# A change to a kernel

A Trainium2 kernel in Tile for eight cores. Each change is traced through the code before it is run; then its result is given, and at the end why.

## The inputs

From the reference program:

~~~python
D_MODEL = 1024
BATCH = 1
SEQ = 512
DEPTH = 2
GRID_W = 64
CTX_LEN = 256
EPS = 1e-6
N_Q_HEADS = 8
N_KV_HEADS = 2
HEAD_DIM = 64
Q_PER_KV = N_Q_HEADS // N_KV_HEADS
ATTN_WIDTH = N_Q_HEADS * HEAD_DIM
KV_WIDTH = N_KV_HEADS * HEAD_DIM
Q_BLOCK = 128
ROPE_THETA = 10000.0
POOL_WINDOWS = (2, 4, 8, 16)
POOL_GROUP = 128
POOL_WIDTH = POOL_GROUP * len(POOL_WINDOWS)
SG_GROUPS = 4
SG_GROUP_WIDTH = 128
SG_CHUNK = 128
SG_WIDTH = SG_GROUPS * SG_GROUP_WIDTH
CONV_WIDTH = 512
CONV_K = 3
EVEN_IN = ATTN_WIDTH + 2 * KV_WIDTH + POOL_WIDTH
ODD_IN = 2 * SG_WIDTH + 3 * CONV_WIDTH
MIX_WIDTH = ATTN_WIDTH + POOL_WIDTH
N_GROUPS = 4
EXPERTS_PER_GROUP = 4
N_EXPERTS = N_GROUPS * EXPERTS_PER_GROUP
TOP_K = 2
D_EXPERT = 256
kernel_name = 'hybrid_diffusion_attn_pool_sgmlp_conv_hmoe'
~~~

The reference program's inputs, by name, type and shape, before any split over the cores:

~~~text
x: bfloat16 [1, 512, 1024]
c: bfloat16 [1, 1024]
ctx: bfloat16 [1, 256, 1024]
c_ctx: bfloat16 [1024]
mod_w: bfloat16 [2, 1024, 6144]
mod_b: bfloat16 [2, 6144]
norm1_g: bfloat16 [2, 1024]
norm2_g: bfloat16 [2, 1024]
even_w_in: bfloat16 [1, 1024, 1280]
q_gain: bfloat16 [1, 64]
k_gain: bfloat16 [1, 64]
pool_w: bfloat16 [1, 4, 128, 128]
pool_scale: bfloat16 [1, 512]
even_w_out: bfloat16 [1, 1024, 1024]
odd_w_in: bfloat16 [1, 1024, 2560]
sg_gain: bfloat16 [1, 4, 128]
sg_w: bfloat16 [1, 4, 128, 128]
sg_b: bfloat16 [1, 4, 128]
conv_w: bfloat16 [1, 3, 1, 512]
odd_w_out: bfloat16 [1, 1024, 1024]
router_g_w: bfloat16 [2, 1024, 4]
router_g_b: bfloat16 [2, 4]
router_e_w: bfloat16 [2, 1024, 16]
router_e_b: bfloat16 [2, 16]
w_gate: bfloat16 [2, 16, 1024, 256]
w_up: bfloat16 [2, 16, 1024, 256]
w_down: bfloat16 [2, 16, 256, 1024]
~~~

## The kernel

This version passes the check below. Parts that the changes do not touch are left out, as marked.

~~~python
import numpy as np
import ml_dtypes
import concourse.bass as bass
from concourse import mybir
from concourse.kernels.custom_comms import mesh
AF = mybir.ActivationFunctionType
ALU = mybir.AluOpType
AX = mybir.AxisListType
BF = mybir.dt.bfloat16
F32 = mybir.dt.float32
G = [list(range(8))]
EPS = 1e-6
LNEXP = "natural_log_exp_and_others"
SILU = "silu_and_others"
def input_shard_spec():
    r = ("core_a", "core_b", "hbm")
    return {
        "ctx": (None, r, None),
        "w_gate": (None, r, None, None),
        "w_up": (None, r, None, None),
        "w_down": (None, r, None, None),
    }
def _consts():
    ident = np.eye(128)
# ... lines 25 to 60 left out
def kernel(tc, ins, outs):
    nc = tc.nc
    V, S, P, T, SY = nc.vector, nc.scalar, nc.gpsimd, nc.tensor, nc.sync
# ... lines 64 to 70 left out
    def sb(name, bufs=1):
        cm = tc.sbuf_pool(name=name, bufs=bufs)
        return cm
    with sb("main") as mp, nc.allow_low_precision("bf16 intermediates"), nc.allow_non_contiguous_dma("small tables"):
        S.preload_act_table_set(LNEXP)
        pid = SY.partition_id()
        pidA = S.partition_id()
        pidV = V.partition_id()
        def tile(shape, dt, name, bufs=None):
            if name[:2] in ("e0", "e1"):
                name = "e" + name[2:]
            return mp.tile(shape, dt, name=name, tag=name, **({} if bufs is None else {"bufs": bufs}))
        ET = mybir.EngineType
        sp_order = tc.manual_schedule(engines={ET.SP, ET.PE, ET.Activation, ET.DVE})
        sp_order.__enter__()
        chain = []
        DEPTH = 5
        RING = 13
        gates = {}
        pending_gate = []
        def gate(name):
            pending_gate.append(name)
        def open_gate(name, inst):
            for i in gates.get(name, ()):
                tc.add_manual_dep(i, inst.ins.name, mybir.DependencyInfo(mybir.DependencyClass.Sync, mybir.DependencyReason.DATA), reason="weights behind an exchange")
        def wload(out_ap, in_ap):
            i = SY.dma_start(out=out_ap, in_=in_ap).ins
            if len(chain) >= DEPTH:
                tc.add_manual_dep(i, chain[-DEPTH].name, mybir.DependencyInfo(mybir.DependencyClass.Sync, mybir.DependencyReason.DATA), reason="bounded DMA queue")
            chain.append(i)
            while pending_gate:
                gates.setdefault(pending_gate.pop(), []).append(i)
        def wload_k(out_t, in_ap, n=2):
            src = in_ap.rearrange("(k p) n -> p k n", p=128)
            for k in range(0, 8, n):
                wload(out_t[:, k : k + n, :], src[:, k : k + n, :])
        def wslot(name, k=8):
            return mp.tile([128, k, 4096 // k], BF, name=name, tag="wring", bufs=RING)
# ... lines 109 to 112 left out
        def bank(tag, shape, dt, name):
            return pspool.tile(shape, dt, name=name, tag=tag)
        def pair(tag, name):
            return pspool.tile([128, 2, 512], F32, name=name, tag=tag)
        def warm(n, cols=256, tag="W"):
            wt = bank(tag, [128, 512], F32, "warm")
            for _ in range(2 * n):
                T.matmul(wt[:, 0:cols], lhsT=wz[:, 0:128], rhs=wz[:, 0:cols], start=True, stop=True)
        warm(7)
        xr = mp.tile([112, 1024], BF, name="xr", tag="e_yr0")
        S.dma_start(out=xr[0:64, :], in_=ins["x"][0, bass.ds(pidA * 64, 64), :])
        S.dma_start(out=xr[64:96, :], in_=ins["ctx"][0])
        S.dma_start(out=xr[96:104, :], in_=ins["x"][0, bass.ds(((pidA + 1) % 8) * 64, 8), :])
        S.dma_start(out=xr[104:112, :], in_=ins["x"][0, bass.ds(((pidA + 7) % 8) * 64 + 56, 8), :])
# ... lines 127 to 129 left out
        P.dma_start(out=vt3a[0:16, :], in_=ins["norm1_g"].rearrange("l (k p) -> (l k) p", p=128))
        P.dma_start(out=vt2[:], in_=ins["mod_b"].rearrange("l (k p) -> (l k) p", p=128))
        for i, nm in ((0, "q_gain"), (1, "k_gain")):
            P.dma_start(out=vt3a[16 + i : 17 + i, :].rearrange("a (h d) -> a h d", h=2), in_=ins[nm][0:1, :].unsqueeze(1).to_broadcast([1, 2, 64]))
        P.dma_start(out=vt3b[0:16, :], in_=ins["norm2_g"].rearrange("l (k p) -> (l k) p", p=128))
        P.dma_start(out=vt3b[16:20, :], in_=ins["pool_scale"].rearrange("l (k p) -> (l k) p", p=128))
        P.dma_start(out=vt3b[20:32, :], in_=ins["conv_w"][0, :, 0, :].rearrange("w (k p) -> (w k) p", p=128))
# ... lines 137 to 141 left out
        ident, bd, rotm, ones_d, emat, ones = (cb[:, 128 * i : 128 * (i + 1)] for i in range(6))
        mwA = mp.tile([128, 8, 256], BF, name="mwA", tag="e_hT")
# ... lines 144 to 153 left out
        wp = wslot("wp")
# ... lines 155 to 159 left out
        mwB = wslot("mwB")
# ... lines 161 to 167 left out
        for hf in range(2):
            wload(wo0a[64 * hf : 64 * hf + 64, :, :], wo[256 * hf : 256 * hf + 256, :].rearrange("(k p) n -> p k n", p=64))
        wo0 = [wo0a[:, i, :] for i in range(4)] + [wo0p[:, i, :] for i in range(4)]
# ... lines 171 to 173 left out
        def load_router(l):
            SY.dma_start(out=rw[:, l, :, 0:4], in_=ins["router_g_w"][l].rearrange("(k p) n -> p k n", p=128))
            SY.dma_start(out=rw[:, l, :, 4:20], in_=ins["router_e_w"][l].rearrange("(k p) n -> p k n", p=128))
            SY.dma_start(out=rb[:, l, 0:4], in_=ins["router_g_b"][l : l + 1, :])
            SY.dma_start(out=rb[:, l, 4:20], in_=ins["router_e_b"][l : l + 1, :])
        load_router(0)
        SY.dma_start(out=sel[:].rearrange("p a b -> p (a b)"), in_=sel_d[bass.ds(pid, 1), :, :].rearrange("a p n -> (a p) n"))
        wg, wu, wd = [], [], []
        def load_moe(l):
            g, u, d = wslot(f"wg{l}", 16), wslot(f"wu{l}", 16), wslot(f"wd{l}", 4)
            def load_down():
                for e in range(2):
                    for m in range(2):
                        wload(d[:, 2 * e + m, :], ins["w_down"][l, e, 128 * m : 128 * m + 128, :])
            for e in range(2):
                if e == 1:
                    if l == 1:
                        load_down()
                    gate(f"t{l}")
                for t_, nm in ((g, "w_gate"), (u, "w_up")):
                    src = ins[nm][l, e].rearrange("(k p) n -> p k n", p=128)
                    for k in (0, 4):
                        wload(t_[:, 8 * e + k : 8 * e + k + 4, :], src[:, k : k + 4, :])
            if l == 0:
                load_down()
            wg.append(g[:].rearrange("p (e k) n -> p e k n", e=2))
            wu.append(u[:].rearrange("p (e k) n -> p e k n", e=2))
            wd.append(d[:].rearrange("p (e m) n -> p e m n", e=2))
        load_moe(0)
        mwL = []
        for hf in range(2):
            t_ = mp.tile([128, 8, 384], BF, name=f"mwL{hf}", tag="wring", bufs=RING)
            wload_k(t_, ins["mod_w"][1, :, bass.ds(pid * 768 + 384 * hf, 384)], 4)
            mwL.append(t_)
        sgw = tile([64, 4, 128], BF, "sgw")
        SY.dma_start(out=sgw[:], in_=ins["sg_w"][0, :, bass.ds((pid % 2) * 64, 64), :].rearrange("g p q -> p g q"))
        sgb = tile([1, 4, 64], BF, "sgb")
        SY.dma_start(out=sgb[:], in_=ins["sg_b"][0:1, :, bass.ds((pid % 2) * 64, 64)])
        sgg = tile([64, 512], BF, "sgg")
        SY.dma_start(out=sgg[:], in_=ins["sg_gain"][0:1].rearrange("a g c -> a (g c)").to_broadcast([64, 512]))
        w1 = ins["odd_w_in"][0]
        wi1 = {}
        for lo in (512, 1024, 2048, 0, 1536):
            wi1[lo] = wslot(f"wi1_{lo}")
            if lo == 0:
                for q in range(4):
                    gate(f"a2a0{q}")
                    wload(wi1[lo][:, 2 * q : 2 * q + 2, :], w1[256 * q : 256 * q + 256, lo : lo + 512].rearrange("(k p) n -> p k n", p=128))
            else:
                wload_k(wi1[lo], w1[:, lo : lo + 512])
        wo1 = []
        for hf in range(2):
            t_ = wslot(f"wo1_{hf}", 4)
            for j in range(4):
                wload(t_[:, j, :], ins["odd_w_out"][0, 512 * hf + 128 * j : 512 * hf + 128 * j + 128, :])
                wo1.append(t_[:, j, :])
        gate("vn")
        load_router(1)
        load_moe(1)
# ... lines 233 to 236 left out
        zr = tile([128, 10, 4, 2], F32, "zr")
# ... lines 238 to 244 left out
        rcv = {"B": tile([128, 8, 4], F32, "rcvB"), "L": tile([128, 8, 6], F32, "rcvL")}
        cc_open = []
        def cc_begin(outs_, n):
            if cc_open:
                cc_open.pop().__exit__(None, None, None)
            cm = tc.collective(replica_groups=G, shared_outs=outs_, sems=n)
            cc = cm.__enter__()
            cc_open.append(cm)
            return cc, list(cc.sems)
        def xch(ccs, out_ap, in_ap, pattern="R P f -> S P R f", a2a=False):
            cc, free = ccs
            sem = free.pop(0)
            kw = {"rearrange" if a2a else "repeat": pattern}
            inc = cc.remote_dma_broadcast_einops(out_ap, in_ap, remote_sem=sem, **kw)
            cc.wait_inc(sem, inc, acquire=[out_ap])
        ccA = cc_begin([mAr[:], kvall[:], rcv["B"][:]], 3)
        def rsqrt(out_ap, in_ap, tmp_ap):
            S.activation(out=tmp_ap, in_=in_ap, func=AF.Ln, bias=epst[0 : in_ap.shape[0], :])
            S.activation(out=out_ap, in_=tmp_ap, func=AF.Exp, scale=-0.5)
        def bt(ap, n=8):
            return ap.unsqueeze(2).to_broadcast([128, n, 64])
        xT = tile([128, 8, 64], F32, "xT")
        mix0 = tile([128, 8, 64], BF, "mix0")
        mod1 = tile([128, 2, 16], F32, "mod1")
        mB = tile([128, 32], F32, "mB")
        mL = tile([128, 48], F32, "mL")
# ... lines 271 to 275 left out
        V.tensor_copy(out=ct[:], in_=pst[:])
        ce = tile([128, 16], F32, "ce")
        S.activation(out=ce[:], in_=ct[:], func=AF.Exp, scale=-1.0)
        V.tensor_scalar_add(out=ce[:], in0=ce[:], scalar1=1.0)
        V.reciprocal(out=ce[:], in_=ce[:])
        sc = tile([128, 16], BF, "sc")
        V.tensor_mul(out=sc[:], in0=ct[:], in1=ce[:])
        scv = sc[:].rearrange("p (v k) -> p k v", v=2)
        xn = mp.tile([112, 1024], BF, name="xn", tag="e_yr1")
        ss = tile([112, 1], F32, "ss")
        S.activation(out=xn[:], in_=xr[:], func=AF.Square, scale=1.0 / 32.0, accum_out=ss[:])
# ... lines 287 to 302 left out
        V.tensor_copy(out=vb[:], in_=psv2[:])
        T.transpose(psv3[:], vt3a[:], ident[0:18, 0:18])
        V.tensor_copy(out=vc[:, 0:16], in_=psv3[:, 0:16])
        V.tensor_copy(out=vc[:, 32:34], in_=psv3[:, 16:18])
# ... lines 307 to 309 left out
        S.copy(out=xT[:], in_=pxr[:])
        V.tensor_scalar_mul(out=xn[:], in0=xr[:], scalar1=rs[:])
        warm(2)
        pxo = bank("d2", [128, 8, 64], BF, "pxo")
        pxc = bank("s2", [128, 4, 32], BF, "pxc")
        pxd = bank("d0", [128, 4, 32], BF, "pxd")
        pxh = bank("W", [128, 8, 16], BF, "pxh")
        for k in range(8):
            T.transpose(pxo[:, k, :], xn[0:64, 128 * k : 128 * k + 128], ident[0:64, 0:64])
        for k in range(8):
            T.transpose((pxc if k < 4 else pxd)[:, k % 4, :], xn[64:96, 128 * k : 128 * k + 128], ident[64:96, 64:96])
        for k in range(8):
            T.transpose(pxh[:, k, :], xn[96:112, 128 * k : 128 * k + 128], ident[96:112, 96:112])
        V.tensor_add(out=mod1[:], in0=mAr[:].rearrange("p r (t v) -> p v (r t)", v=2), in1=vb[:, 0:16].unsqueeze(1).to_broadcast([128, 2, 16]))
        V.scalar_tensor_tensor(out=mod1[:, :, 8:16], in0=mod1[:, :, 8:16], scalar=1.0, in1=vc[:, 0:8].unsqueeze(1).to_broadcast([128, 2, 8]), op0=ALU.add, op1=ALU.mult)
        aO = tile([128, 8, 64], BF, "aO")
        aCs, aCd = tile([128, 4, 32], BF, "aCs"), tile([128, 4, 32], BF, "aCd")
        aC = [(aCs if k < 4 else aCd)[:, k % 4, :] for k in range(8)]
        aH = tile([128, 8, 16], BF, "aH")
        aO32 = mp.tile([128, 8, 64], F32, name="aO32", tag="o_tmp")
        for lo in (0, 4):
            c = slice(lo, lo + 4)
            V.tensor_mul(out=aO32[:, c], in0=pxo[:, c], in1=bt(mod1[:, 0, 8 + lo : 12 + lo], 4))
        for lo, eng in ((0, P), (4, V)):
            c = slice(lo, lo + 4)
            eng.tensor_add(out=aO[:, c], in0=aO32[:, c], in1=bt(mod1[:, 0, lo : lo + 4], 4))
        for k in range(4):
            S.activation(out=aCs[:, k, :], in_=pxc[:, k, :], func=AF.Identity, scale=mod1[:, 1, 8 + k : 9 + k], bias=mod1[:, 1, k : k + 1])
        aC32 = tile([128, 4, 32], F32, "aC32")
        V.tensor_mul(out=aC32[:], in0=pxd[:], in1=mod1[:, 1, 12:16].unsqueeze(2).to_broadcast([128, 4, 32]))
        V.tensor_add(out=aCd[:], in0=aC32[:], in1=mod1[:, 1, 4:8].unsqueeze(2).to_broadcast([128, 4, 32]))
        aH32 = tile([128, 8, 16], F32, "aH32")
        V.tensor_mul(out=aH32[:], in0=pxh[:], in1=mod1[:, 0, 8:16].unsqueeze(2).to_broadcast([128, 8, 16]))
        V.tensor_add(out=aH[:], in0=aH32[:], in1=mod1[:, 0, 0:8].unsqueeze(2).to_broadcast([128, 8, 16]))
        kvT = tile([128, 2, 96], BF, "kvT")
        qT = tile([128, 4, 64], BF, "qT")
        pm = tile([128, 4, 80], F32, "pm")
        cos, sin = rope[:, 0:64], rope[:, 64:128]
        warm(2, tag="d1")
        psk = bank("s2", [128, 96], F32, "psk")
        psvv = bank("d1", [128, 96], F32, "psvv")
        def kvmm(ps, c0, own):
            for k in range(8):
                if own:
                    T.matmul(ps[:, 32:96], lhsT=wkv[:, k, c0 : c0 + 128], rhs=aO[:, k, :], start=k == 0, stop=k == 7, skip_group_check=True)
                else:
                    T.matmul(ps[:, 0:32], lhsT=wkv[:, k, c0 : c0 + 128], rhs=aC[k], start=False, stop=k == 7, skip_group_check=True)
        kvmm(psk, 0, True)
        kvmm(psk, 0, False)
# ... lines 359 to 361 left out
        S.activation(out=k_sq[:], in_=psk[:], func=AF.Square)
        gk = tile([128, 64], BF, "gk")
        V.tensor_scalar_mul(out=gk[:], in0=psk[:, 32:96], scalar1=kg)
# ... lines 365 to 373 left out
        V.scalar_tensor_tensor(out=t1[:], in0=psk[:, 32:96], scalar=kg, in1=cos, op0=ALU.mult, op1=ALU.mult)
        V.tensor_mul(out=t2[:], in0=prk[:, 1, 0:64], in1=sin)
        V.tensor_add(out=t1[:], in0=t1[:], in1=t2[:])
        S.copy(out=kvT[:, 1, :], in_=psvv[:])
        V.scalar_tensor_tensor(out=kvT[:, 0, 0:32], in0=psk[:, 0:32], scalar=kg, in1=k_l1[:, 0:32], op0=ALU.mult, op1=ALU.mult)
# ... lines 379 to 389 left out
        def qmm(hq):
            for j in range(2):
                for k in range(8):
                    for h in range(2):
                        c0 = 256 * h + 64 * (2 * hq + j)
                        T.matmul(psq[hq][64 * h : 64 * h + 64, j, :], lhsT=wq[:, k, c0 : c0 + 64], rhs=aO[:, k, :], start=k == 0, stop=k == 7)
# ... lines 396 to 403 left out
        for hq in range(2):
            prq.append(pair(f"d{1 + hq}", "prq"))
            T.matmul(prq[hq][:, 0, 0:128], lhsT=bd, rhs=fl(q_sq[:, cs[hq]]), start=True, stop=True)
            T.matmul(prq[hq][:, 1, 0:128], lhsT=rotm, rhs=fl(gq[:, cs[hq]]), start=True, stop=True)
            rsqrt(q_l1[:, fs[hq]], prq[hq][:, 0, 0:128], q_l0[:, fs[hq]])
            V.tensor_mul(out=q2[:, cs[hq]], in0=prq[hq][:, 1, 0:128].rearrange("p (a b) -> p a b", a=2), in1=sinb)
            V.tensor_add(out=q1[:, cs[hq]], in0=q1[:, cs[hq]], in1=q2[:, cs[hq]])
        for hq in range(2):
            V.tensor_mul(out=fl(qT[:, cs[hq]]), in0=fl(q1[:, cs[hq]]), in1=q_l1[:, fs[hq]])
        psp = bank("s2", [128, 4, 80], F32, "psp")
        for g in range(4):
            for k in range(8):
                T.matmul(psp[:, g, 0:64], lhsT=wp[:, k, 128 * g : 128 * g + 128], rhs=aO[:, k, :], start=g + k == 0, stop=k == 7, skip_group_check=True)
                T.matmul(psp[:, g, 64:80], lhsT=wp[:, k, 128 * g : 128 * g + 128], rhs=aH[:, k, :], start=False, stop=k == 7, skip_group_check=True)
        mask = ptab[:, 0:80]
        V.tensor_mul(out=pm[:, :, 8:80], in0=psp[:, :, 0:72], in1=mask[:, 8:80].unsqueeze(1).to_broadcast([128, 4, 72]))
        V.tensor_mul(out=pm[:, :, 0:8], in0=psp[:, :, 72:80], in1=mask[:, 0:8].unsqueeze(1).to_broadcast([128, 4, 8]))
        s2 = tile([128, 4, 80], F32, "s2")
        s4 = tile([128, 3, 80], F32, "s4")
        s8 = tile([128, 2, 80], F32, "s8")
        s16 = tile([128, 1, 80], F32, "s16")
        P.tensor_add(out=s2[:, :, 1:79], in0=pm[:, :, 0:78], in1=pm[:, :, 1:79])
        P.tensor_add(out=s4[:, :, 2:78], in0=s2[:, 1:4, 1:77], in1=s2[:, 1:4, 3:79])
        P.tensor_add(out=s8[:, :, 4:76], in0=s4[:, 1:3, 2:74], in1=s4[:, 1:3, 6:78])
        P.tensor_add(out=s16[:, :, 8:72], in0=s8[:, 1:2, 4:68], in1=s8[:, 1:2, 12:76])
# ... lines 429 to 432 left out
        P.tensor_sub(out=db[:], in0=dd[:], in1=pm[:, :, 8:72])
        psv4 = bank("W", [128, 32], BF, "psv4")
        T.transpose(psv4[:], vt3b[:], ident[0:32, 0:32])
        V.tensor_copy(out=vc[:, 16:32], in_=psv4[:, 0:16])
        V.tensor_copy(out=vc[:, 34:50], in_=psv4[:, 16:32])
        nm = tile([128, 2, 128], BF, "nm")
        pT = tile([128, 4, 768], BF, "pT")
        on = tile([128, 2, 2, 64], BF, "on")
# ... lines 441 to 444 left out
        def blk(b):
            half, kv = b // 2, b % 2
            return half, slice(64 * kv, 64 * kv + 64), slice(128 * half, 128 * half + 128)
        def at_S(b):
            half, rows, q_ = blk(b)
            lq = qflat[rows, q_]
            pss = pair(f"d{b % 3}", "pss")
            T.matmul(pss[:, 0, :], lhsT=lq, rhs=kflat[rows, 0:512], start=True, stop=True)
            T.matmul(pss[:, 1, 0:256], lhsT=lq, rhs=kflat[rows, 512:768], start=True, stop=True)
            V.tensor_reduce(out=mxz[:, b, 0:1], in_=fl(pss[:])[:, 0:768], axis=AX.X, op=ALU.max, negate=True)
            stt[b] = pss
        def at_M(b):
            half, rows, q_ = blk(b)
            mx = mxb[rows, 128 * b : 128 * b + 128]
            T.matmul(mx, lhsT=mxz[:, b, :], rhs=ident, start=True, stop=True)
            S.copy(out=nm[rows, half, :], in_=mx)
        def at_T1(b):
            half, rows, q_ = blk(b)
            pT_ = fl(stt[b][:])
            for t in range(6):
                T.matmul(pT_[:, 128 * t : 128 * t + 128], lhsT=kflat[rows, 128 * t : 128 * t + 128], rhs=qflat[rows, q_], start=t % 4 == 0, stop=False, skip_group_check=True)
        def at_T2(b):
            half, rows, q_ = blk(b)
            pT_ = fl(stt[b][:])
            for lo, n in ((0, 4), (512, 2)):
                T.matmul(pT_[:, lo : lo + 128 * n].rearrange("p (n q) -> p n q", n=n), lhsT=emat[rows, :], rhs=nm[rows, half : half + 1, :].to_broadcast([64, n, 128]), start=False, stop=True, skip_group_check=True)
            S.activation(out=pT[:, b, :], in_=pT_[:, 0:768], func=AF.Exp, scale=0.125)
        def at_V(b, po):
            half, rows, q_ = blk(b)
            for t in range(6):
                T.matmul(po[:, half, b % 2, :], lhsT=pT[:, b, 128 * t : 128 * t + 128], rhs=vs[:, t, b % 2, :], start=t == 0, stop=t == 5)
        def at_N(half, po):
            rc = tile([128, 2, 1], F32, f"rc{half}")
            V.reciprocal(out=rc[:], in_=po[:, half, :, 64:65])
            V.tensor_mul(out=on[:, half], in0=po[:, half, :, 0:64], in1=rc[:].to_broadcast([128, 2, 64]))
            pot_ = bank("W", [128, 128], BF, "pot_")
            T.transpose(pot_[:], on[:, half].rearrange("p v d -> p (v d)"), ident)
            V.tensor_copy(out=mix0[:, 2 * half : 2 * half + 2, :], in_=pot_[:].rearrange("p (a b) -> p a b", a=2))
        def mod_piece(w, key, ccs, ps):
            n = len(w)
            for j, (t_, c0_) in enumerate(w):
                for k in range(8):
                    T.matmul(ps[:, j : j + 1], lhsT=t_[:, k, c0_ : c0_ + 128], rhs=sc[:, k : k + 1], start=k == 0, stop=k == 7)
            snd = tile([128, n], F32, "snd" + key)
            V.tensor_copy(out=snd[:], in_=ps)
            xch(ccs, rcv[key][:], snd[:])
        def mod_add(dst, boff, key):
            V.tensor_add(out=dst[:], in0=rcv[key][:].rearrange("p r f -> p (r f)"), in1=vb[:, boff : boff + dst.shape[1]])
        at_S(0)
        psvt = bank("s2", [128, 6, 128], BF, "psvt")
        for t in range(6):
            T.transpose(psvt[:, t, :], vflat[:, 128 * t : 128 * t + 128], ident)
        S.copy(out=vs[:, :, :, 0:64], in_=psvt[:].rearrange("p t (v d) -> p t v d", v=2))
        at_S(1)
        at_S(2)
        po = bank("s2", [128, 2, 2, 65], F32, "po")
        mxb = bank("W", [128, 512], F32, "mxb")
        at_M(0)
        at_T1(0)
        at_M(1)
        at_T2(0)
        at_T1(1)
        at_M(2)
        at_S(3)
        at_T2(1)
        at_T1(2)
        at_V(0, po)
        at_T2(2)
        at_V(1, po)
        at_M(3)
        at_T1(3)
        at_T2(3)
        mod_piece([(mwB, 128 * j) for j in range(4)], "B", ccA, bank("W", [128, 4], F32, "psmoB")[:])
        at_N(0, po)
        at_V(2, po)
        ppl = bank("W", [128, 512], F32, "ppl")
        for g in range(4):
            T.matmul(ppl[:, 64 * g : 64 * g + 64], lhsT=poolw[:, g, :], rhs=db[:, g, :], start=True, stop=True)
        V.tensor_mul(out=mix0[:, 4:8, :], in0=ppl[:, 0:256].rearrange("p (a b) -> p a b", a=4), in1=vc[:, 34:38].unsqueeze(2).to_broadcast([128, 4, 64]))
        def proj_first(w, mix, ms, pss, begin):
            for k in range(8):
                for i, m in enumerate(ms):
                    T.matmul(pss[k // 4][:, k % 4, :], lhsT=w[m][:, 128 * k : 128 * k + 128], rhs=mix[:, m, :], start=begin and k % 4 + i == 0, stop=False, skip_group_check=True)
        def proj_rest(pss, w, mix, ms, h, g, name, nrm):
            tmp = tile([128, 8, 64], F32, "o_tmp")
            hn = tile([128, 8, 64], F32, name)
            for hf in range(2):
                c = slice(4 * hf, 4 * hf + 4)
                for k in range(4 * hf, 4 * hf + 4):
                    for i, m in enumerate(ms):
                        T.matmul(pss[hf][:, k % 4, :], lhsT=w[m][:, 128 * k : 128 * k + 128], rhs=mix[:, m, :], start=False, stop=i == len(ms) - 1, skip_group_check=True)
                V.tensor_mul(out=tmp[:, c], in0=pss[hf][:], in1=bt(g[:, c], 4))
                V.tensor_add(out=hn[:, c], in0=tmp[:, c], in1=h[:, c])
            for hf in range(2):
                nrm.stats(hn, 4 * hf, 4 * hf + 4)
            nrm.scale(hn, 0, 8)
            return hn
        PIECES = ((0, 1), (2, 3), (4, 5), (6,), (7,))
        class Norm:
            def __init__(self, A, B, tag):
                self.A, self.B = A, B
                self.sq = tile([128, 8, 64], BF, "n_sq")
                self.hA = tile([128, 8, 64], F32, "n_hA")
                self.ps = bank(tag, [128, 64], F32, "n_ps")
            def square(self, h, lo, hi):
                S.activation(out=self.sq[:, lo:hi], in_=h[:, lo:hi], func=AF.Square)
            def stats(self, h, lo, hi, square=True):
                if square:
                    self.square(h, lo, hi)
                for k in range(lo, hi):
                    T.matmul(self.ps[:], lhsT=ones_d, rhs=self.sq[:, k, :], start=k == 0, stop=k == 7)
            def scale(self, h, lo, hi):
                V.tensor_mul(out=self.hA[:, lo:hi], in0=h[:, lo:hi], in1=bt(self.A[:, lo:hi], hi - lo))
            def finish(self, sent=None):
                l0 = tile([128, 64], F32, "n_l0")
                l1 = tile([128, 64], F32, "n_l1")
                rsqrt(l1[:], self.ps[:], l0[:])
                t = tile([128, 8, 64], BF, "n_t")
                n = 2 if sent is not None else 4
                for lo in range(0, 8, n):
                    c = slice(lo, lo + n)
                    V.tensor_mul(out=self.hA[:, c], in0=self.hA[:, c], in1=l1[:].unsqueeze(1).to_broadcast([128, n, 64]))
                    self.last = V.tensor_add(out=t[:, c], in0=self.hA[:, c], in1=bt(self.B[:, c], n))
                    if sent is not None:
                        sent(lo // 2, t)
                return t
        def moe_buffers(l):
            tall = tile([128, 4, 8, 2, 64], BF, "e_tall")
            cT = tile([16, 8, 64], BF, "e_cT")
            yr = [tile([128, 8, 2, 64], BF, f"e_yr{q}") for q in range(4)] + [tile([128, 8, 1, 64], BF, "e_yr4")]
            yr[3] = yr[3][:, :, 0:1, :]
            oas = [] if l == 0 else [mp.tile([64, 8, 512], BF, name=f"oa{hf}", tag="wring", bufs=RING) for hf in range(2)]
            ccs = cc_begin([o[:] for o in oas] + [tall[:].rearrange("p a r k t -> p (a r k t)"), cT[:]] + [y[:] for y in yr] + ([rcv["L"][:]] if l == 0 else []), 11 if l == 0 else 15)
            return tall, cT, yr, ccs, oas
        def moe(l, h, nrm, buf, piece, after):
            tall, cT, yr, ccs, oas = buf
            cb2 = tile([128, 2, 512], BF, "e_cb2")
            hT = tile([128, 2, 2, 512], BF, "e_hT")
            t = nrm.finish(lambda q, t_: xch(ccs, tall[:, q].rearrange("p r k t -> p r (k t)"), t_[:, 2 * q : 2 * q + 2, :].rearrange("p k t -> p (k t)")))
            warm(4)
            pl = bank("s2", [64, 20], F32, "pl")
            for k in range(8):
                T.matmul(pl[:], lhsT=t[:, k, :], rhs=rw[:, l, k, :], start=k == 0, stop=False)
            T.matmul(pl[:], lhsT=ones[0:1, 0:64], rhs=rb[:, l, :], start=False, stop=True)
            pgu = {}
            warm(4)
            def gu(e, m, hf):
                if hf == 0:
                    pgu[e, m] = pair(f"d{(2 * e + m) % 3}", "pgu")
                for q in (2 * hf, 2 * hf + 1):
                    for i, w in enumerate((wg, wu)):
                        for k in (2 * q, 2 * q + 1):
                            T.matmul(pgu[e, m][:, i, :], lhsT=w[l][:, e, k, 128 * m : 128 * m + 128], rhs=tall[:, q, :, k % 2, :], start=k == 0, stop=k == 7)
# ... lines 598 to 619 left out
            ee = tile([64, 4], F32, "e_ee")
            S.activation(out=ee[:], in_=ep[:, 0:4], func=AF.Exp, bias=nme[:])
            S.preload_act_table_set(SILU)
            we = tile([64, 4], F32, "e_we")
            ws = tile([64, 1], F32, "e_ws")
            V.scalar_tensor_tensor(out=we[:], in0=ep[:, 0:4], scalar=e8[:, 1:2], in1=ee[:], op0=ALU.is_ge, op1=ALU.mult, accum_out=ws[:])
            V.tensor_mul(out=ws[:], in0=ws[:], in1=gs[:])
            V.reciprocal(out=ws[:], in_=ws[:])
            V.tensor_scalar_mul(out=we[:], in0=we[:], scalar1=ws[:])
            comb = tile([64, 4, 4], BF, "e_comb")
            V.tensor_mul(out=comb[:], in0=goh[:].unsqueeze(2).to_broadcast([64, 4, 4]), in1=we[:].unsqueeze(1).to_broadcast([64, 4, 4]))
            pct = bank("W", [16, 64], BF, "pct")
            T.transpose(pct[:], comb[:].rearrange("p g e -> p (g e)"), ident[0:64, 0:64])
            cTs = tile([16, 64], BF, "e_cTs")
            open_gate(f"t{l}", V.tensor_copy(out=cTs[:], in_=pct[:]))
            xch(ccs, cT[:], cTs[:])
            def bcast(e):
                pcb = bank("s2", [128, 512], F32, "pcb")
                T.matmul(pcb[:], lhsT=sel[:, e, :], rhs=cT[:].rearrange("p r t -> p (r t)"), start=True, stop=True)
                S.copy(out=cb2[:, e, :], in_=pcb[:])
            def act(e, m):
                sg = tile([128, 512], BF, "e_sg", bufs=2)
                S.activation(out=sg[:], in_=pgu[e, m][:, 0, :], func=AF.Silu)
                V.tensor_mul(out=sg[:], in0=sg[:], in1=cb2[:, e, :])
                V.tensor_mul(out=hT[:, e, m, :], in0=pgu[e, m][:, 1, :], in1=sg[:])
            gu(0, 1, 0)
            gu(0, 0, 1)
            bcast(0)
            act(0, 0)
            gu(0, 1, 1)
            act(0, 1)
            gu(1, 0, 0)
            gu(1, 0, 1)
# ... lines 653 to 661 left out
            def down(q, parts):
                if 0 in parts:
                    pyt[q] = pair(f"d{(q + 1) % 3}", "py")
                for i, k in enumerate(PIECES[q]):
                    for p_ in parts:
                        T.matmul(pyt[q][:, i, :], lhsT=wd[l][:, p_ // 2, p_ % 2, 128 * k : 128 * k + 128], rhs=hT[:, p_ // 2, p_ % 2, :], start=p_ == 0, stop=p_ == 3)
            def send(q):
                n = len(PIECES[q])
                ys = tile([128, 8, n, 64], BF, f"e_ys{n}", bufs=2)
                o, i_ = ys[:].rearrange("p s k t -> p k s t"), pyt[q][:, 0:n].rearrange("p k (s t) -> p k s t", s=8)
                yi = S.copy(out=o, in_=i_) if q in (0, 2, 4) else V.tensor_copy(out=o, in_=i_)
                open_gate(f"a2a{l}{q}", yi)
                xch(ccs, yr[q].rearrange("p r k t -> p r (k t)") if q == 3 else yr[q][:].rearrange("p r k t -> p r (k t)"), ys[:].rearrange("p r k t -> p r (k t)"), "R P S F -> S P R F", a2a=True)
            def recv(q):
                n = len(PIECES[q])
                pq = bank("s2", [128, 2, 64], F32, "pq") if q % 2 == 0 else bank("d2", [128, 2, 64], F32, "pq2")
                for r in range(8):
                    T.matmul(pq[:, 0:n].rearrange("p k t -> p (k t)"), lhsT=ident, rhs=yr[q][:, r].rearrange("p k t -> p (k t)"), start=r == 0, stop=r == 7)
                piece(q, pq)
            all_ = (0, 1, 2, 3)
# ... lines 682 to 684 left out
            down(1, all_)
            send(1)
            down(2, all_)
            send(2)
            down(3, all_)
            send(3)
            recv(0)
            down(4, all_)
            send(4)
            recv(1)
            after(0)
            recv(2)
            after(1)
            recv(3)
            after(2)
            recv(4)
            after(3)
            after(4)
        ps = [bank(tg, [128, 4, 64], F32, "o0") for tg in ("d1", "d2")]
        proj_first(wo0, mix0, (0, 1), ps, True)
        at_V(3, po)
        proj_first(wo0, mix0, (4, 5), ps, False)
        at_N(1, po)
        proj_first(wo0, mix0, (6, 7), ps, False)
        mod_add(mB, 16, "B")
        V.scalar_tensor_tensor(out=mB[:, 16:24], in0=mB[:, 16:24], scalar=1.0, in1=vc[:, 16:24], op0=ALU.add, op1=ALU.mult)
        buf = moe_buffers(0)
        nrm = Norm(mB[:, 16:24], mB[:, 8:16], "s2")
        h1 = proj_rest(ps, wo0, mix0, (2, 3), xT, mB[:, 0:8], "h1", nrm)
        h2 = tile([128, 8, 64], F32, "h2")
        nrm2 = []
        def piece0(q, pq):
            if q == 0:
                mod_add(mL, 48, "L")
                for c0, v0 in ((8, 8), (32, 24)):
                    V.scalar_tensor_tensor(out=mL[:, c0 : c0 + 8], in0=mL[:, c0 : c0 + 8], scalar=1.0, in1=vc[:, v0 : v0 + 8], op0=ALU.add, op1=ALU.mult)
                nrm2.append(Norm(mL[:, 8:16], mL[:, 0:8], "W"))
            lo, hi = PIECES[q][0], PIECES[q][-1] + 1
            for i, k in enumerate(PIECES[q]):
                V.scalar_tensor_tensor(out=h2[:, k, :], in0=pq[:, i, :], scalar=mB[:, 24 + k : 25 + k], in1=h1[:, k, :], op0=ALU.mult, op1=ALU.add)
            nrm2[0].square(h2, lo, hi)
            nrm2[0].scale(h2, lo, hi)
        def after0(q):
            nrm2[0].stats(h2, PIECES[q][0], PIECES[q][-1] + 1, False)
        moe(0, h1, nrm, buf, piece0, after0)
        vnr = mp.tile([64, 8, 512], BF, name="vnr", tag="e_tall")
        c2 = cc_begin([vnr[:], zr[:]], 2)
        mix1 = tile([128, 8, 64], BF, "mix1")
        psg = bank("d0", [64, 2, 4, 64], BF, "psg")
        sgT = tile([64, 2, 4, 64], BF, "sgT")
        for s_ in range(2):
            for g in range(4):
                T.transpose(psg[:, s_, g, :], sgw[:, g, 64 * s_ : 64 * s_ + 64], ident[0:64, 0:64])
        a = nrm2[0].finish()
        V.tensor_copy(out=sgT[:], in_=psg[:])
        warm(4)
        pvs = [bank(tg, [64, 256], F32, "pv") for tg in ("s2", "d2")]
        for k in range(8):
            for hf in range(2):
                T.matmul(pvs[hf][:], lhsT=a[:, k, :], rhs=wi1[512][:, k, 256 * hf : 256 * hf + 256], start=k == 0, stop=k == 7)
        def proj4(off, out_ap):
            for j in range(4):
                for k in range(8):
                    T.matmul(out_ap[:, 64 * j : 64 * j + 64], lhsT=wi1[off][:, k, 128 * j : 128 * j + 128], rhs=a[:, k, :], start=k == 0, stop=k == 7)
            return out_ap.rearrange("p (a b) -> p a b", a=4)
        phc, pub = pair("d1", "phc"), pair("d0", "pub")
        phx = proj4(1024, phc[:, 0, 0:256])
        pcg = proj4(2048, phc[:, 1, 0:256])
        pbg = proj4(1536, pub[:, 0, 0:256])
        pu = proj4(0, pub[:, 1, 0:256])
        pss = bank("W", [128, 4, 64], F32, "psS")
        T.matmul(pss[:], lhsT=ones[0:1, :], rhs=sgb[:], start=True, stop=False, skip_group_check=True)
        vsq = tile([64, 512], BF, "vsq")
        vms = tile([64, 4], F32, "vms")
        pvg = mp.tile([64, 512], F32, name="pvg", tag="o_tmp")
        for g in range(4):
            c = slice(128 * g, 128 * g + 128)
            S.activation(out=vsq[:, c], in_=pvs[g // 2][:, 128 * (g % 2) : 128 * (g % 2) + 128], func=AF.Square, scale=128.0 ** -0.5, accum_out=vms[:, g : g + 1])
            if g % 2:
                c = slice(256 * (g // 2), 256 * (g // 2) + 256)
                V.tensor_mul(out=pvg[:, c], in0=pvs[g // 2][:], in1=sgg[:, c])
        vl0 = tile([64, 4], F32, "vl0")
        vl1 = tile([64, 4], F32, "vl1")
        rsqrt(vl1[:], vms[:], vl0[:])
        hx = tile([128, 4, 64], F32, "hx")
        vn = tile([64, 512], BF, "vn")
        for g in range(4):
            c = slice(128 * g, 128 * g + 128)
            if g < 2:
                S.activation(out=vn[:, c], in_=pvg[:, c], func=AF.Copy, scale=vl1[:, g : g + 1])
            else:
                vi = V.tensor_scalar_mul(out=vn[:, c], in0=pvg[:, c], scalar1=vl1[:, g : g + 1])
        open_gate("vn", vi)
        xch(c2, vnr[:], vn[:])
        S.copy(out=hx[:], in_=phx)
        V.tensor_mul(out=z[:, :, 1:65], in0=pcg, in1=hx[:])
        ze = tile([128, 4, 2], F32, "ze")
        V.tensor_copy(out=ze[:, :, 0:1], in_=z[:, :, 1:2])
        V.tensor_copy(out=ze[:, :, 1:2], in_=z[:, :, 64:65])
        xch(c2, zr[:, 1:9].rearrange("p r a b -> p r (a b)"), ze[:].rearrange("p a b -> p (a b)"))
        cw = [vc[:, 38 + 4 * w : 42 + 4 * w] for w in range(3)]
        zc = tile([128, 4, 64], F32, "zc")
        zt = tile([128, 4, 64], F32, "zt")
        V.tensor_mul(out=zc[:], in0=z[:, :, 1:65], in1=bt(cw[1], 4))
        V.tensor_mul(out=zt[:], in0=z[:, :, 0:64], in1=bt(cw[0], 4))
        V.tensor_add(out=zc[:], in0=zc[:], in1=zt[:])
        V.tensor_mul(out=zt[:], in0=z[:, :, 2:66], in1=bt(cw[2], 4))
        V.tensor_add(out=zc[:], in0=zc[:], in1=zt[:])
        u = tile([128, 4, 64], F32, "u")
        S.copy(out=u[:], in_=pu)
        vp = mp.tile([64, 2, 512], BF, name="vp", tag="e_yr3")
        V.tensor_copy(out=vp[:], in_=vnr[:, bass.ds((pidV // 2) * 2, 2), :])
        zh = tile([128, 4, 2], F32, "zh")
        V.tensor_mul(out=zh[:, :, 0:1], in0=zr[:, bass.ds(pidV, 1), :, 1:2].rearrange("p a k b -> p (a k) b"), in1=cw[0].unsqueeze(2))
        V.tensor_mul(out=zh[:, :, 1:2], in0=zr[:, bass.ds(pidV + 2, 1), :, 0:1].rearrange("p a k b -> p (a k) b"), in1=cw[2].unsqueeze(2))
        V.tensor_add(out=zc[:, :, 0:1], in0=zc[:, :, 0:1], in1=zh[:, :, 0:1])
        V.tensor_add(out=zc[:, :, 63:64], in0=zc[:, :, 63:64], in1=zh[:, :, 1:2])
        V.tensor_mul(out=mix1[:, 4:8, :], in0=pbg, in1=zc[:])
        for g in range(4):
            for s_ in range(2):
                T.matmul(pss[:, g, :], lhsT=vp[:, s_, 128 * g : 128 * g + 128], rhs=sgT[:, s_, g, :], start=False, stop=s_ == 1, skip_group_check=True)
        V.tensor_mul(out=mix1[:, 0:4, :], in0=pss[:], in1=u[:])
        ps = [bank(tg, [128, 4, 64], F32, "o1") for tg in ("d1", "d2")]
        proj_first(wo1, mix1, (4, 5, 6, 7), ps, True)
        buf = moe_buffers(1)
        nrm = Norm(mL[:, 32:40], mL[:, 24:32], "s2")
        h3 = proj_rest(ps, wo1, mix1, (0, 1, 2, 3), h2, mL[:, 16:24], "h3", nrm)
        hbs = {}
        def piece1(q, pq):
            hbs[q] = tile([128, 2, 64], BF, "hb", bufs=2)
            for i, k in enumerate(PIECES[q]):
                V.scalar_tensor_tensor(out=hbs[q][:, i, :], in0=pq[:, i, :], scalar=mL[:, 40 + k : 41 + k], in1=h3[:, k, :], op0=ALU.mult, op1=ALU.add)
        def after1(q):
            ccs, oas = buf[3], buf[4]
            n, k0 = len(PIECES[q]), PIECES[q][0]
            pot = bank("W", [64, 2, 128], BF, "pot")
            for i in range(n):
                T.transpose(pot[:, i, :], hbs[q][:, i, :], ident)
            ot = tile([64, 128 * n], BF, f"ot{q}")
            S.copy(out=ot[:], in_=pot[:, 0:n].rearrange("p a b -> p (a b)"))
            oa = oas[k0 // 4][:, :, 128 * (k0 % 4) : 128 * (k0 % 4) + 128 * n]
            xch(ccs, oa, ot[:])
            SY.dma_start(out=out[0].rearrange("(r p) d -> p r d", r=8)[:, :, 128 * k0 : 128 * k0 + 128 * n], in_=oa)
# ... lines 828 to 832 left out
~~~

## The check

Each version is built for the chip and then run in the instruction-level simulator with its race detector on. The run must end, and the outputs must be finite and agree with the reference within bounds. A version can fail by a data race, a semaphore race, a deadlock, NaN or inf, wrong values, a read of memory that it has not written, or a refusal by the build. The simulator fills memory that was never written with NaN and refuses most reads of bytes that still belong to an earlier tile. Tile gives a tile its slot at its first write; tiles of one tag take their slots in the order in which the code first writes them, while other ready work may be reordered; a deadlock over slots is found when the kernel is built.

## Change 1, to the kernel above

~~~diff
--- before.py
+++ after.py
@@ -76,6 +76,7 @@
         pid = SY.partition_id()
         pidA = S.partition_id()
         pidV = V.partition_id()
+        pidP = P.partition_id()
         def tile(shape, dt, name, bufs=None):
             if name[:2] in ("e0", "e1"):
                 name = "e" + name[2:]
@@ -186,13 +187,13 @@
                     for m in range(2):
                         wload(d[:, 2 * e + m, :], ins["w_down"][l, e, 128 * m : 128 * m + 128, :])
             for e in range(2):
-                if e == 1:
-                    if l == 1:
-                        load_down()
-                    gate(f"t{l}")
-                for t_, nm in ((g, "w_gate"), (u, "w_up")):
-                    src = ins[nm][l, e].rearrange("(k p) n -> p k n", p=128)
-                    for k in (0, 4):
+                if e == 1 and l == 1:
+                    load_down()
+                for k in (0, 4):
+                    if e == 1 and k == 4:
+                        gate(f"t{l}")
+                    for t_, nm in ((g, "w_gate"), (u, "w_up")):
+                        src = ins[nm][l, e].rearrange("(k p) n -> p k n", p=128)
                         wload(t_[:, 8 * e + k : 8 * e + k + 4, :], src[:, k : k + 4, :])
             if l == 0:
                 load_down()
@@ -213,14 +214,13 @@
         SY.dma_start(out=sgg[:], in_=ins["sg_gain"][0:1].rearrange("a g c -> a (g c)").to_broadcast([64, 512]))
         w1 = ins["odd_w_in"][0]
         wi1 = {}
+        behind = {(0, 0): 0, (0, 2): 1, (1536, 0): 2, (1536, 2): 3, (1536, 3): 4}
         for lo in (512, 1024, 2048, 0, 1536):
             wi1[lo] = wslot(f"wi1_{lo}")
-            if lo == 0:
-                for q in range(4):
-                    gate(f"a2a0{q}")
-                    wload(wi1[lo][:, 2 * q : 2 * q + 2, :], w1[256 * q : 256 * q + 256, lo : lo + 512].rearrange("(k p) n -> p k n", p=128))
-            else:
-                wload_k(wi1[lo], w1[:, lo : lo + 512])
+            for q in range(4):
+                if (lo, q) in behind:
+                    gate(f"a2a0{behind[lo, q]}")
+                wload(wi1[lo][:, 2 * q : 2 * q + 2, :], w1[256 * q : 256 * q + 256, lo : lo + 512].rearrange("(k p) n -> p k n", p=128))
         wo1 = []
         for hf in range(2):
             t_ = wslot(f"wo1_{hf}", 4)
@@ -322,10 +322,10 @@
             T.transpose(pxh[:, k, :], xn[96:112, 128 * k : 128 * k + 128], ident[96:112, 96:112])
         V.tensor_add(out=mod1[:], in0=mAr[:].rearrange("p r (t v) -> p v (r t)", v=2), in1=vb[:, 0:16].unsqueeze(1).to_broadcast([128, 2, 16]))
         V.scalar_tensor_tensor(out=mod1[:, :, 8:16], in0=mod1[:, :, 8:16], scalar=1.0, in1=vc[:, 0:8].unsqueeze(1).to_broadcast([128, 2, 8]), op0=ALU.add, op1=ALU.mult)
-        aO = tile([128, 8, 64], BF, "aO")
+        aOH = tile([128, 8, 80], BF, "aOH")
+        aO, aH = aOH[:, :, 0:64], aOH[:, :, 64:80]
         aCs, aCd = tile([128, 4, 32], BF, "aCs"), tile([128, 4, 32], BF, "aCd")
         aC = [(aCs if k < 4 else aCd)[:, k % 4, :] for k in range(8)]
-        aH = tile([128, 8, 16], BF, "aH")
         aO32 = mp.tile([128, 8, 64], F32, name="aO32", tag="o_tmp")
         for lo in (0, 4):
             c = slice(lo, lo + 4)
@@ -340,7 +340,7 @@
         V.tensor_add(out=aCd[:], in0=aC32[:], in1=mod1[:, 1, 4:8].unsqueeze(2).to_broadcast([128, 4, 32]))
         aH32 = tile([128, 8, 16], F32, "aH32")
         V.tensor_mul(out=aH32[:], in0=pxh[:], in1=mod1[:, 0, 8:16].unsqueeze(2).to_broadcast([128, 8, 16]))
-        V.tensor_add(out=aH[:], in0=aH32[:], in1=mod1[:, 0, 0:8].unsqueeze(2).to_broadcast([128, 8, 16]))
+        V.tensor_add(out=aH, in0=aH32[:], in1=mod1[:, 0, 0:8].unsqueeze(2).to_broadcast([128, 8, 16]))
         kvT = tile([128, 2, 96], BF, "kvT")
         qT = tile([128, 4, 64], BF, "qT")
         pm = tile([128, 4, 80], F32, "pm")
@@ -413,8 +413,7 @@
         psp = bank("s2", [128, 4, 80], F32, "psp")
         for g in range(4):
             for k in range(8):
-                T.matmul(psp[:, g, 0:64], lhsT=wp[:, k, 128 * g : 128 * g + 128], rhs=aO[:, k, :], start=g + k == 0, stop=k == 7, skip_group_check=True)
-                T.matmul(psp[:, g, 64:80], lhsT=wp[:, k, 128 * g : 128 * g + 128], rhs=aH[:, k, :], start=False, stop=k == 7, skip_group_check=True)
+                T.matmul(psp[:, g, :], lhsT=wp[:, k, 128 * g : 128 * g + 128], rhs=aOH[:, k, :], start=k == 0, stop=k == 7)
         mask = ptab[:, 0:80]
         V.tensor_mul(out=pm[:, :, 8:80], in0=psp[:, :, 0:72], in1=mask[:, 8:80].unsqueeze(1).to_broadcast([128, 4, 72]))
         V.tensor_mul(out=pm[:, :, 0:8], in0=psp[:, :, 72:80], in1=mask[:, 0:8].unsqueeze(1).to_broadcast([128, 4, 8]))
@@ -457,7 +456,7 @@
             half, rows, q_ = blk(b)
             mx = mxb[rows, 128 * b : 128 * b + 128]
             T.matmul(mx, lhsT=mxz[:, b, :], rhs=ident, start=True, stop=True)
-            S.copy(out=nm[rows, half, :], in_=mx)
+            (V.tensor_copy if b == 3 else S.copy)(out=nm[rows, half, :], in_=mx)
         def at_T1(b):
             half, rows, q_ = blk(b)
             pT_ = fl(stt[b][:])
@@ -497,29 +496,30 @@
         S.copy(out=vs[:, :, :, 0:64], in_=psvt[:].rearrange("p t (v d) -> p t v d", v=2))
         at_S(1)
         at_S(2)
-        po = bank("s2", [128, 2, 2, 65], F32, "po")
+        pob = bank("s2", [128, 264], F32, "po")
+        po = pob[:, 0:260].rearrange("p (h v d) -> p h v d", h=2, v=2)
         mxb = bank("W", [128, 512], F32, "mxb")
         at_M(0)
         at_T1(0)
+        at_T2(0)
         at_M(1)
-        at_T2(0)
         at_T1(1)
+        at_T2(1)
         at_M(2)
         at_S(3)
-        at_T2(1)
         at_T1(2)
+        at_T2(2)
         at_V(0, po)
-        at_T2(2)
-        at_V(1, po)
+        mod_piece([(mwB, 128 * j) for j in range(4)], "B", ccA, pob[:, 260:264])
         at_M(3)
         at_T1(3)
         at_T2(3)
-        mod_piece([(mwB, 128 * j) for j in range(4)], "B", ccA, bank("W", [128, 4], F32, "psmoB")[:])
-        at_N(0, po)
+        at_V(1, po)
         at_V(2, po)
         ppl = bank("W", [128, 512], F32, "ppl")
         for g in range(4):
             T.matmul(ppl[:, 64 * g : 64 * g + 64], lhsT=poolw[:, g, :], rhs=db[:, g, :], start=True, stop=True)
+        at_N(0, po)
         V.tensor_mul(out=mix0[:, 4:8, :], in0=ppl[:, 0:256].rearrange("p (a b) -> p a b", a=4), in1=vc[:, 34:38].unsqueeze(2).to_broadcast([128, 4, 64]))
         def proj_first(w, mix, ms, pss, begin):
             for k in range(8):
@@ -536,6 +536,7 @@
                 V.tensor_mul(out=tmp[:, c], in0=pss[hf][:], in1=bt(g[:, c], 4))
                 V.tensor_add(out=hn[:, c], in0=tmp[:, c], in1=h[:, c])
             for hf in range(2):
+                warm(2 - hf)
                 nrm.stats(hn, 4 * hf, 4 * hf + 4)
             nrm.scale(hn, 0, 8)
             return hn
@@ -587,7 +588,6 @@
                 T.matmul(pl[:], lhsT=t[:, k, :], rhs=rw[:, l, k, :], start=k == 0, stop=False)
             T.matmul(pl[:], lhsT=ones[0:1, 0:64], rhs=rb[:, l, :], start=False, stop=True)
             pgu = {}
-            warm(4)
             def gu(e, m, hf):
                 if hf == 0:
                     pgu[e, m] = pair(f"d{(2 * e + m) % 3}", "pgu")
@@ -628,11 +628,6 @@
             V.tensor_scalar_mul(out=we[:], in0=we[:], scalar1=ws[:])
             comb = tile([64, 4, 4], BF, "e_comb")
             V.tensor_mul(out=comb[:], in0=goh[:].unsqueeze(2).to_broadcast([64, 4, 4]), in1=we[:].unsqueeze(1).to_broadcast([64, 4, 4]))
-            pct = bank("W", [16, 64], BF, "pct")
-            T.transpose(pct[:], comb[:].rearrange("p g e -> p (g e)"), ident[0:64, 0:64])
-            cTs = tile([16, 64], BF, "e_cTs")
-            open_gate(f"t{l}", V.tensor_copy(out=cTs[:], in_=pct[:]))
-            xch(ccs, cT[:], cTs[:])
             def bcast(e):
                 pcb = bank("s2", [128, 512], F32, "pcb")
                 T.matmul(pcb[:], lhsT=sel[:, e, :], rhs=cT[:].rearrange("p r t -> p (r t)"), start=True, stop=True)
@@ -643,6 +638,11 @@
                 V.tensor_mul(out=sg[:], in0=sg[:], in1=cb2[:, e, :])
                 V.tensor_mul(out=hT[:, e, m, :], in0=pgu[e, m][:, 1, :], in1=sg[:])
             gu(0, 1, 0)
+            pct = bank("W", [16, 64], BF, "pct")
+            T.transpose(pct[:], comb[:].rearrange("p g e -> p (g e)"), ident[0:64, 0:64])
+            cTs = tile([16, 64], BF, "e_cTs")
+            open_gate(f"t{l}", V.tensor_copy(out=cTs[:], in_=pct[:]))
+            xch(ccs, cT[:], cTs[:])
             gu(0, 0, 1)
             bcast(0)
             act(0, 0)
@@ -688,22 +688,24 @@
             send(2)
             down(3, all_)
             send(3)
-            recv(0)
             down(4, all_)
             send(4)
+            recv(0)
             recv(1)
             after(0)
+            warm(1)
             recv(2)
             after(1)
+            warm(1)
             recv(3)
             after(2)
+            warm(2)
             recv(4)
             after(3)
             after(4)
         ps = [bank(tg, [128, 4, 64], F32, "o0") for tg in ("d1", "d2")]
-        proj_first(wo0, mix0, (0, 1), ps, True)
         at_V(3, po)
-        proj_first(wo0, mix0, (4, 5), ps, False)
+        proj_first(wo0, mix0, (0, 1, 4, 5), ps, True)
         at_N(1, po)
         proj_first(wo0, mix0, (6, 7), ps, False)
         mod_add(mB, 16, "B")
@@ -736,8 +738,8 @@
             for g in range(4):
                 T.transpose(psg[:, s_, g, :], sgw[:, g, 64 * s_ : 64 * s_ + 64], ident[0:64, 0:64])
         a = nrm2[0].finish()
-        V.tensor_copy(out=sgT[:], in_=psg[:])
-        warm(4)
+        S.copy(out=sgT[:], in_=psg[:])
+        warm(3)
         pvs = [bank(tg, [64, 256], F32, "pv") for tg in ("s2", "d2")]
         for k in range(8):
             for hf in range(2):
@@ -759,10 +761,11 @@
         pvg = mp.tile([64, 512], F32, name="pvg", tag="o_tmp")
         for g in range(4):
             c = slice(128 * g, 128 * g + 128)
-            S.activation(out=vsq[:, c], in_=pvs[g // 2][:, 128 * (g % 2) : 128 * (g % 2) + 128], func=AF.Square, scale=128.0 ** -0.5, accum_out=vms[:, g : g + 1])
-            if g % 2:
-                c = slice(256 * (g // 2), 256 * (g // 2) + 256)
-                V.tensor_mul(out=pvg[:, c], in0=pvs[g // 2][:], in1=sgg[:, c])
+            pv_ = pvs[g // 2][:, 128 * (g % 2) : 128 * (g % 2) + 128]
+            S.activation(out=vsq[:, c], in_=pv_, func=AF.Square, scale=128.0 ** -0.5, accum_out=vms[:, g : g + 1])
+        for hf in (0, 1):
+            c = slice(256 * hf, 256 * hf + 256)
+            V.tensor_mul(out=pvg[:, c], in0=pvs[hf][:], in1=sgg[:, c])
         vl0 = tile([64, 4], F32, "vl0")
         vl1 = tile([64, 4], F32, "vl1")
         rsqrt(vl1[:], vms[:], vl0[:])
@@ -773,14 +776,13 @@
             if g < 2:
                 S.activation(out=vn[:, c], in_=pvg[:, c], func=AF.Copy, scale=vl1[:, g : g + 1])
             else:
-                vi = V.tensor_scalar_mul(out=vn[:, c], in0=pvg[:, c], scalar1=vl1[:, g : g + 1])
-        open_gate("vn", vi)
+                V.tensor_scalar_mul(out=vn[:, c], in0=pvg[:, c], scalar1=vl1[:, g : g + 1])
         xch(c2, vnr[:], vn[:])
         S.copy(out=hx[:], in_=phx)
         V.tensor_mul(out=z[:, :, 1:65], in0=pcg, in1=hx[:])
         ze = tile([128, 4, 2], F32, "ze")
         V.tensor_copy(out=ze[:, :, 0:1], in_=z[:, :, 1:2])
-        V.tensor_copy(out=ze[:, :, 1:2], in_=z[:, :, 64:65])
+        open_gate("vn", V.tensor_copy(out=ze[:, :, 1:2], in_=z[:, :, 64:65]))
         xch(c2, zr[:, 1:9].rearrange("p r a b -> p r (a b)"), ze[:].rearrange("p a b -> p (a b)"))
         cw = [vc[:, 38 + 4 * w : 42 + 4 * w] for w in range(3)]
         zc = tile([128, 4, 64], F32, "zc")
@@ -795,20 +797,19 @@
         vp = mp.tile([64, 2, 512], BF, name="vp", tag="e_yr3")
         V.tensor_copy(out=vp[:], in_=vnr[:, bass.ds((pidV // 2) * 2, 2), :])
         zh = tile([128, 4, 2], F32, "zh")
-        V.tensor_mul(out=zh[:, :, 0:1], in0=zr[:, bass.ds(pidV, 1), :, 1:2].rearrange("p a k b -> p (a k) b"), in1=cw[0].unsqueeze(2))
-        V.tensor_mul(out=zh[:, :, 1:2], in0=zr[:, bass.ds(pidV + 2, 1), :, 0:1].rearrange("p a k b -> p (a k) b"), in1=cw[2].unsqueeze(2))
-        V.tensor_add(out=zc[:, :, 0:1], in0=zc[:, :, 0:1], in1=zh[:, :, 0:1])
-        V.tensor_add(out=zc[:, :, 63:64], in0=zc[:, :, 63:64], in1=zh[:, :, 1:2])
-        V.tensor_mul(out=mix1[:, 4:8, :], in0=pbg, in1=zc[:])
+        P.tensor_mul(out=zh[:, :, 0:1], in0=zr[:, bass.ds(pidP, 1), :, 1:2].rearrange("p a k b -> p (a k) b"), in1=cw[0].unsqueeze(2))
+        P.tensor_mul(out=zh[:, :, 1:2], in0=zr[:, bass.ds(pidP + 2, 1), :, 0:1].rearrange("p a k b -> p (a k) b"), in1=cw[2].unsqueeze(2))
+        P.tensor_add(out=zc[:, :, 0:64:63], in0=zc[:, :, 0:64:63], in1=zh[:])
         for g in range(4):
             for s_ in range(2):
                 T.matmul(pss[:, g, :], lhsT=vp[:, s_, 128 * g : 128 * g + 128], rhs=sgT[:, s_, g, :], start=False, stop=s_ == 1, skip_group_check=True)
         V.tensor_mul(out=mix1[:, 0:4, :], in0=pss[:], in1=u[:])
+        V.tensor_mul(out=mix1[:, 4:8, :], in0=pbg, in1=zc[:])
         ps = [bank(tg, [128, 4, 64], F32, "o1") for tg in ("d1", "d2")]
-        proj_first(wo1, mix1, (4, 5, 6, 7), ps, True)
+        proj_first(wo1, mix1, (0, 1, 2, 3), ps, True)
         buf = moe_buffers(1)
         nrm = Norm(mL[:, 32:40], mL[:, 24:32], "s2")
-        h3 = proj_rest(ps, wo1, mix1, (0, 1, 2, 3), h2, mL[:, 16:24], "h3", nrm)
+        h3 = proj_rest(ps, wo1, mix1, (4, 5, 6, 7), h2, mL[:, 16:24], "h3", nrm)
         hbs = {}
         def piece1(q, pq):
             hbs[q] = tile([128, 2, 64], BF, "hb", bufs=2)
~~~

### Trace

1. Hunks, in order.
 - `pidP = P.partition_id()`: a new register value on GpSimd.
 - `load_moe`: the k loop goes outside the g/u loop, and the gate `t{l}` moves to e=1, k=4.
 - `behind`: gates a2a00 to a2a04 are spread over wi1[0] and wi1[1536].
 - `aO` and `aH` become views of `aOH` [128,8,80].
 - `psp` (tag s2) gets one 80-column matmul per (g,k).
 - `at_M(3)` copies on VectorE.
 - `po` becomes a view of `pob` (s2), whose columns 260:264 replace `psmoB` (tag W). The attention order changes, and `at_N(0)` moves between the `ppl` matmuls and the read of `ppl` (both W).
 - `proj_rest`: `warm(2 - hf)` (W).
 - `moe`: one warm goes, and the `pct` block (W) moves after `gu(0, 1, 0)`.
 - recv(0) moves after send(4), and `warm(1)`, `warm(1)`, `warm(2)` (W) come between the receives.
 - `proj_first(wo0...)` is merged after `at_V(3)`.
 - `sgT` is copied on ScalarE, `warm(3)`, the `pvg` multiplies move to a later loop, gate `vn` moves to the second `ze` copy.
 - The `zh`/`zc` edge work goes to GpSimd, and the mix1 halves swap order.

2. Gates. Does every gate attach to a load that its opener does not need? For t0, the e=1, k=4 gate load waits for `cTs`; `cTs` depends on the router and `pct`, and layer-0 router weights are loaded by `load_router(0)` before `load_moe(0)`. The e=0 `w_gate` and `w_up` weights and half of those of e=1 precede the gate. In wi1, q runs 0..3, so `wi1[lo][:, 2q:2q+2]` covers all 8 k slices; for lo=1536 the gates fall at q=0, 2, 3 (a2a02, 03, 04), all sends of layer 0, before wi1 is consumed. Each `open_gate` still has an instruction. For "vn", the opener is now the `ze` copy, which needs only `pcg` and `hx`, hence wi1[2048] and wi1[1024], loaded earlier on SP. Closed.

3. `aOH`. Are both parts written before `rhs=aOH[:, k, :]`? The two add loops write columns 0:64, and `V.tensor_add(out=aH, ...)` writes 64:80. `psp[:, g, :]` is 80 columns of fp32; four groups take 1280 bytes, inside one 2 KiB bank. g=0: k=0 starts and k=7 stops; g=1 starts only afterwards. The start clears bits and not data, as the Trainium skill's PSUM page says, so group 0 keeps its sums. Closed.

4. `pob`. 264*4 = 1056 bytes, one bank. at_V(0) finishes its six matmuls (t=5) before `mod_piece` starts j=0; each j runs k=0..7 whole; then at_V(1). No group is open across another start. The VectorE copy of 260:264 and the later PE writes share a bank, and Tile orders same-bank accesses of two engines within a tensor. Closed.

5. Attention order. at_T1(0) writes d0, at_T2(0) follows at_M(0), and its exp frees d0 before at_S(3) takes it. `mxb` takes tag W at at_M(0) and is last read at at_M(3), copied by VectorE before at_T2(3). That copy reads PSUM and writes bf16 to SBUF, which is legal. Closed.

6. Tag W after `mxb`: how many slots has it? The pool's own line is left out, but `pair` is [128,2,512] fp32, 4 KiB, two banks, under d0, d1 and d2: six banks. Tags s2 and W take the last two of eight. So W has exactly one slot.

7. Does the moved `at_N(0, po)` fit one slot? Order in the code:
 - `ppl = bank("W", ...)`, and four matmuls for g=0..3 write it.
 - `at_N(0, po)`: VectorE `reciprocal`, `tensor_mul` into `on`; `pot_ = bank("W", ...)`; `T.transpose(pot_[:], ...)`; `V.tensor_copy(out=mix0[:, 0:2, :], in_=pot_[:]...)`.
 - `V.tensor_mul(out=mix0[:, 4:8, :], in0=ppl[:, 0:256]...)`, the only reader of `ppl`.
 The transpose is the first write of `pot_`, so it needs the slot of `ppl`, which is released only after that last multiply. On VectorE the multiply stands behind the copy of `pot_`, which needs the transpose. Can VectorE take the multiply first? `tc.manual_schedule(engines={ET.SP, ET.PE, ET.Activation, ET.DVE})` was entered at the top and covers DVE, with no exit in the printed lines. With the code's order kept on DVE, transpose waits for multiply, multiply for copy, copy for transpose: a cycle. Before the change `at_N(0)` ended ahead of `ppl`, and there was none.

8. The added warms in `moe(0)`. `piece0` at q=0 makes `Norm(mL[:, 8:16], mL[:, 0:8], "W")`; `after(0)` runs `stats` on k=0,1 and first writes `n_ps` in W. `warm(1)` then asks for a new tile of W. `n_ps` is still to receive k=2..7 from after(1) to after(4) and to be read by `finish()`'s Ln. On PE, in code order, the warm stands before stats(2..3). It waits for a release that depends on PE work behind it: a second cycle of the same kind. In layer 1 `after1` uses short `pot` tiles in W and `Norm` is in s2, so the warms fit there. `proj_rest`'s warms also find W free, since `Norm` is in s2.

9. Moved `pct`. It comes after `gu(0, 1, 0)` and before `bcast(0)`, the first reader of `cT`. Its W slot is free of the earlier warm. recv(0) uses s2 and recv(1) d2 after send(4) has read the d2 tile of down(4). In order.

10. Projections. k=0 and k=4 with i=0 start their banks; m = 0, 1, 4, 5, then 6, 7, then 2, 3 in `proj_rest`: all eight. For wo1, 0..3 and then 4..7. Complete.

11. GpSimd edges. `zr` slots 0..9 indexed by pidP and pidP+2, at most 9. `zc[:, :, 0:64:63]` names columns 0 and 63, matching `zh`'s two. All are in SBUF, so no PSUM operand reaches GpSimd; `pbg` (PSUM) stays with VectorE, whose multiply reads `zc` after the GpSimd add under Tile's dependency. `pvg` is complete before `vn` reads it. These hold.

12. Weighing. Two slot cycles stand on the single-slot tag W: `pot_` against the unread `ppl`, met first, and the warm against the live `n_ps`. Both rest on program order being kept on DVE and PE. If the scheduler could hoist the `ppl` multiply and the stats matmuls, both would dissolve; the manual schedule names exactly those engines, which speaks against it. The forecast is a deadlock over slots, found when the kernel is built, at `at_N(0, po)`.

Verdict before the run: it deadlocks (chance of passing: 20 in 100).

### Result

The version deadlocked.

~~~text
concourse.bass_interp.DeadlockException: Deadlock detected!
Tile pot__761 (needed by I-762, InstMatmult from kernel.py::480) is waiting for a slot of tag 'W' of pool 'ps' (bufs=1); all of that tag's slots are held by ppl_753.
If the tiles on a line above must be live at the same time, raise bufs= for their tag or give some of them another tag.
Core 0, ins I-200, InstDMACopy from kernel.py::98 deadlocked waiting for instruction I-978, InstTensorCopy from kernel.py::644 to complete in instruction I-200
Core 0, ins I-201, InstDMACopy from kernel.py::98 deadlocked waiting for instruction I-200, InstDMACopy from kernel.py::98 to start in instruction I-201
Core 0, ins I-202, InstDMACopy from kernel.py::98 deadlocked waiting for instruction I-201, InstDMACopy from kernel.py::98 to start in instruction I-202
Core 0, ins I-207, InstDMACopy from kernel.py::98 deadlocked waiting for instruction I-205, InstDMACopy from kernels/tile_own_f1fdfb0
~~~

## Trying a fix

Step 7: `pot__761`, first written by I-762, needs W's only slot, held by `ppl_753`. The repair here reads `ppl` before `pot_` is written. Step 8's same slip needs the layer-0 warms moved off W; `d0` is free after `send(2)`'s copy, so keep them there.

~~~diff
--- before.py
+++ after.py
@@ -520,6 +520,6 @@
         for g in range(4):
             T.matmul(ppl[:, 64 * g : 64 * g + 64], lhsT=poolw[:, g, :], rhs=db[:, g, :], start=True, stop=True)
+        V.tensor_mul(out=mix0[:, 4:8, :], in0=ppl[:, 0:256].rearrange("p (a b) -> p a b", a=4), in1=vc[:, 34:38].unsqueeze(2).to_broadcast([128, 4, 64]))
         at_N(0, po)
-        V.tensor_mul(out=mix0[:, 4:8, :], in0=ppl[:, 0:256].rearrange("p (a b) -> p a b", a=4), in1=vc[:, 34:38].unsqueeze(2).to_broadcast([128, 4, 64]))
         def proj_first(w, mix, ms, pss, begin):
             for k in range(8):
@@ -694,11 +694,11 @@
             recv(1)
             after(0)
-            warm(1)
+            warm(1, tag="d0")
             recv(2)
             after(1)
-            warm(1)
+            warm(1, tag="d0")
             recv(3)
             after(2)
-            warm(2)
+            warm(2, tag="d0")
             recv(4)
             after(3)
~~~

The multiply now releases `ppl` before `pot_` asks for W. The receive warms use `d0`, whose last printed `py` is read by `send(2)`, so `n_ps` can keep W until `finish()`; the next `d0` tile, `psg`, comes later. The warm tile of 2 KiB fits the 4 KiB slot of `pair`, and no bank is added. The remaining risk is a fault hidden by the first one, in the moved weight gates or the GpSimd edge work. Chance of passing: 83 in 100.

The patched version passed the check.

The pass confirms that the two hunks together clear the check; the patched version was not run on a chip. It cures the fault: `ppl` is read before `pot_` is first written. The four `ppl` matmuls stay ahead of `at_N(0, po)`, whose VectorE work now follows the multiply and so can no longer run beside those matmuls. `moe` serves both layers, so layer 1's receive warms also move to `d0`. The warm hunk was not tested alone, and step 8's cycle was never shown.

## Why change 1 failed

The rule, from the message and from written order being kept on DVE and PE: a one-slot tag cannot hold a second tile until the first's last use is done, so that use may not stand behind work on the second. Before the change, `at_N(0, po)` stood wholly ahead of `ppl`, so `pot_` had been read before `ppl` was first written, and no warm stood between the receives.

On a chip. The build stops while the instructions are being ordered, so no program exists and nothing reaches a chip.

The trace in hindsight. The forecast was right. Step 7 decided it, and the result settles its doubt whether VectorE could take the multiply first.

Step 6 inferred one slot for W from bank counts because the pool line is left out; the message's bufs=1 confirms it. Step 8's second cycle is not shown by this message, since the build stopped earlier, and no run tested it alone. The patched version does not have it: its receive warms take `tag="d0"`.

Step 3 has a slip of wording: its "two add loops" are one loop of two adds, and its conclusion stands. Step 12 is wrong that hoisting the stats matmuls would dissolve the second cycle: those for k=4 to 7 need the results of recv(2) to recv(4), whose matmuls also stand behind the first of the added receive warms on PE.

To carry over. When a change moves or adds a block that takes a one-slot tag, list that tag's tiles in the order of their first writes and check that no use of the earlier tile stands behind work on the later tile on an engine kept in written order.
